# A change to a kernel

A Trainium2 kernel in raw Bass. Each change is traced through the code before it is run; then its result is given, and at the end why.

## The inputs

From the reference program:

~~~python
D_MODEL = 1024
BATCH = 1
SEQ = 512
DEPTH = 2
DEC_BATCH = 8
DEC_SEQ = 8
PAST_LEN = 2048
PAGE_SIZE = 128
N_HEADS = 16
KV_HEADS = 4
GROUP = N_HEADS // KV_HEADS
HEAD_DIM = 64
Q_DIM = N_HEADS * HEAD_DIM
KV_DIM = KV_HEADS * HEAD_DIM
QKV_DIM = Q_DIM + 2 * KV_DIM
WINDOW = 128
BLOCK = 128
ROPE_THETA = 10000.0
SSM_GROUP_CH = 16
SSM_GROUPS = D_MODEL // SSM_GROUP_CH
SSM_STATE = 64
N_EXPERT_GROUPS = 4
EXPERTS_PER_GROUP = 8
N_EXPERTS = N_EXPERT_GROUPS * EXPERTS_PER_GROUP
TOP_K = 2
EXPERT_FF = 128
N_ATTN_LAYERS = (DEPTH + 1) // 2
N_SSM_LAYERS = DEPTH // 2
NORM_EPS = 1e-5
F32 = jnp.float32
kernel_name = 'hybrid_swa_sink_s5_hmoe_step'
~~~

The reference program's inputs, by name, type and shape:

~~~text
x_prompt: float32 [1, 512, 1024]
x_sample: float32 [8, 8, 1024]
cache_k: float32 [1, 8, 128, 4, 64]
cache_v: float32 [1, 8, 128, 4, 64]
state_ssm_re: float32 [1, 8, 64, 64]
state_ssm_im: float32 [1, 8, 64, 64]
norm_mix: float32 [2, 1024]
norm_ffn: float32 [2, 1024]
norm_final: float32 [1024]
attn_w_qkv: float32 [1, 1024, 1536]
attn_b_qkv: float32 [1, 1536]
attn_w_o: float32 [1, 1024, 1024]
attn_b_o: float32 [1, 1024]
attn_sinks: float32 [1, 16]
ssm_a_re: float32 [1, 64, 64]
ssm_a_im: float32 [1, 64, 64]
ssm_log_dt: float32 [1, 64]
ssm_b_re: float32 [1, 64, 64, 16]
ssm_b_im: float32 [1, 64, 64, 16]
ssm_c_re: float32 [1, 64, 16, 64]
ssm_c_im: float32 [1, 64, 16, 64]
ssm_d: float32 [1, 1024]
ssm_w_glu_a: float32 [1, 1024, 1024]
ssm_w_glu_b: float32 [1, 1024, 1024]
moe_w_router_group: float32 [2, 1024, 4]
moe_b_router_group: float32 [2, 4]
moe_w_router_expert: float32 [2, 1024, 32]
moe_b_router_expert: float32 [2, 32]
moe_w_gate: float32 [2, 32, 1024, 128]
moe_w_up: float32 [2, 32, 1024, 128]
moe_w_down: float32 [2, 32, 128, 1024]
~~~

## The kernel

This version passes the check below. Parts that the changes do not touch are left out, as marked.

~~~python
import math
from contextlib import ExitStack
import numpy as np
import concourse.bass as bass
from concourse import mybir
FP = mybir.dt.float32
I32 = mybir.dt.int32
U32 = mybir.dt.uint32
ALU = mybir.AluOpType
ACT = mybir.ActivationFunctionType
AX = mybir.AxisListType
P = 128
D = 1024
SEQ = 512
NSEQ, DSEQ = 8, 8
NTOK = SEQ + NSEQ * DSEQ
NT = 5
ROWS = [P, P, P, P, NSEQ * DSEQ]
PAST = 2048
NH, KVH, HD = 16, 4, 64
GRP = NH // KVH
QD, KVD = NH * HD, KVH * HD
QKV = QD + 2 * KVD
NBLK = SEQ // P
SCALE = HD ** -0.5
BIG = 1.0e30
EPS = 1e-5
KC = D // P
NG, EPG = 4, 8
NE = NG * EPG
FF = 128
CAP = 64
PAIRS = NE // 2
ROUNDS = PAIRS // 2
OVT = (2 * NTOK - 1) // CAP
OVP = (OVT + 1) // 2
NPAIR = PAIRS + OVP
NONE = 8192.0
NGR, CH, ST = 64, 16, 64
GP = NGR // 2
L = 8
NCH = NTOK // L
PCH = SEQ // L
BP = 4
NB = GP // BP
TAPS = BP * 9 * CH
ROT_AT = 2 * TAPS
RHO_AT = ROT_AT + 2 * BP * PCH
BLK_F = RHO_AT + BP * PCH
IN_F = 2 * GP * CH + 2 * 9 * GP
RS = 4
XS = 4
NS = 3
RW = 3072
def bc(ap, shape):
    return ap.to_broadcast(shape)
def build(nc, x_prompt, x_sample, cache_k, cache_v, st_re, st_im, norm_mix, norm_ffn, norm_final,
# ... lines 58 to 61 left out
    with ctx:
        def sem(name):
            return ctx.enter_context(nc.semaphore(name))
        def sb(name, shape, dt=FP):
            return ctx.enter_context(nc.sbuf_tensor(name, shape, dt))
        X = sb("X", [P, NT, D])
        XNT = sb("XNT", [P, NT * D + KC * NTOK])
        XN = XNT[:, 0:NT * D].rearrange("p (t d) -> p t d", t=NT)
        XT = XNT[:, NT * D:].rearrange("p (c t) -> p c t", c=KC)
        RING = sb("RING", [P, RS, RW])
        IDENT = sb("IDENT", [P, P])
        UPPER = sb("UPPER", [P, P])
        ONES = sb("ONES", [P, P])
        GAM = sb("GAM", [P, D])
        SS = sb("SS", [P, 5, NT])
        RSTD = sb("RSTD", [P, 5, NT])
        IOTA = sb("IOTA", [P, P])
        TOKID = sb("TOKID", [P, NT, 2])
        E64 = sb("E64", [P, 32])
        PIDX = sb("PIDX", [P, 1], I32)
        PMOD = sb("PMOD", [P, 2])
        PMI = sb("PMI", [P, 2], I32)
        EPSC = sb("EPSC", [P, 1])
        ROT = sb("ROT", [P, 3, GP])
        DCOL = sb("DCOL", [P, 2, GP])[96:96 + CH]
        OVR = sb("OVR", [P, 2, 1 + 2 * OVP], I32)
        PH_F = 24192
        PH = sb("PH", [P, PH_F])
        class Area:
            def __init__(self, base=0):
                self.at = base
            def take(self, n, parts=P):
                v = PH[0:parts, self.at:self.at + n]
                self.at += n
                assert self.at <= PH_F, self.at
                return v
        PSUM = ctx.enter_context(nc.psum_tensor("PSUM", [P, 8, 512], FP))
        def bank(i, n=1):
            return PSUM[:, i:i + n, :]
        xn_d = [nc.dram_tensor("xn_scratch", (NTOK, D), FP).ap()] * 2
        y_d = [nc.dram_tensor("y_scratch", (2 * NTOK, D), FP).ap()] * 2
        blk_d = nc.dram_tensor("block_scratch", (NB, P, BLK_F), FP).ap()
        in_d = nc.dram_tensor("input_scratch", (P, IN_F), FP).ap()
        XBASE = PH_F - XS * RW
        ZER = PH[:, PH_F - D:PH_F]
        def slot(k):
            if k >= RS + XS:
                return XNT[:, (k - RS - XS) * RW:(k - RS - XS + 1) * RW]
            return RING[:, k, :] if k < RS else PH[:, XBASE + (k - RS) * RW:XBASE + (k - RS + 1) * RW]
        IOI = ZER[:, 0:P].bitcast(I32)
        a = Area()
        QT = a.take(KC * SEQ).rearrange("p (c t) -> p c t", c=KC)
        QTS = a.take(NH * 64, 64).rearrange("p (s n) -> p s n", s=NSEQ)
        OT = PH[:, 0:KC * NTOK].rearrange("p (c t) -> p c t", c=KC)
        KT = a.take(KVH * SEQ).rearrange("p (h t) -> p h t", h=KVH)
        KTS = a.take(KVH * 64, 64).rearrange("p (h t) -> p h t", h=KVH)
        V = a.take(NT * KVD).rearrange("p (t n) -> p t n", t=NT)
        VC = a.take(NSEQ * KVD).rearrange("p (s n) -> p s n", s=NSEQ)
        BQKV = a.take(QKV)
        MPCUR = a.take(2 * P)
        MPREV, MCUR = MPCUR[:, 0:P], MPCUR[:, P:2 * P]
        MSC = a.take(P)
        MSN = a.take(120)
        SINK = a.take(NH)
        SINKS = a.take(1)
        SM = a.take(64)
        CS = a.take(NT * 64).rearrange("p (t n) -> p t n", t=NT)
        BO = PH[:, KC * NTOK:KC * NTOK + D]
        at0 = a.at
        QR = a.take(QD + KVD)
        TA = a.take(QD + KVD)
        TB = a.take(QD + KVD)
        QO = a.take(2 * QD).rearrange("p (b n) -> p b n", b=2)
        KD = a.take(2 * 512).rearrange("p (b n) -> p b n", b=2)
        CK = a.take(NSEQ * KVD).rearrange("p (s n) -> p s n", s=NSEQ)
        CT = a.take(2 * GP * CH).rearrange("p (r g c) -> p r g c", r=2, g=GP)
        PW = a.take(2 * 9 * GP).rearrange("p (r k g) -> p r k g", r=2, k=9)
        CF = a.take(2 * GP).rearrange("p (r g) -> p r g", r=2)
        PT1, PT2 = [a.take(4 * GP).rearrange("p (k g) -> p k g", k=4) for _ in range(2)]
        XNF = XN.rearrange("p t d -> p (t d)")
        NAT = XNF[0:32, 0:24 * P].rearrange("p (k n) -> p k n", k=24)
        CL = XNF[:, 24 * P:40 * P].rearrange("p (k n) -> p k n", k=16)
        VQ = XNF[:, 0:4 * TAPS].rearrange("p (b r n) -> p b r n", b=2, r=2)
        VT1, VT2 = XNF[:, 4 * TAPS:5 * TAPS], XNF[:, 5 * TAPS:6 * TAPS]
        at_b = 6 * TAPS
        BBI = XNF[:, at_b:at_b + 2 * GP * CH].rearrange("p (r g c) -> p r g c", r=2, g=GP)
        BBQ = XNF[:, 0:2 * GP * CH].rearrange("p (r g c) -> p r g c", r=2, g=GP)
        at_b += 2 * GP * CH
        PWRQ = XNF[:, at_b:at_b + 2 * 9 * GP].rearrange("p (r k g) -> p r k g", r=2, k=9)
# ... lines 151 to 153 left out
        SB_ = a.take(2 * 1024).rearrange("p (b n) -> p b n", b=2)
        PT = a.take(2 * 1024).rearrange("p (b n) -> p b n", b=2)
        OD = CK[:, 0:4, 0:P]
        KCT = XT[0:64, :, :].rearrange("p c t -> p (c t)")[:, 0:NSEQ * KVH * P].rearrange(
            "p (s h k) -> p s h k", s=NSEQ, h=KVH)
        O = XN
        a = Area(KC * NTOK + D)
        HG = GP // 2
        ER = a.take(2 * HG * PCH).rearrange("p (r g j) -> p r g j", r=2, g=HG)
        ET1, ET2 = [a.take(HG * PCH // 2) for _ in range(2)]
        RHO = a.take(HG * PCH).rearrange("p (g j) -> p g j", g=HG)
        EP = a.take(6 * 2 * GP).rearrange("p (n r g) -> p n r g", n=6, r=2)
        ES = a.take(3 * GP).rearrange("p (k g) -> p k g", k=3)
        EQ = a.take(2 * 2 * GP).rearrange("p (b r g) -> p b r g", b=2, r=2)
        assert a.at <= XBASE - (KC + 1) * 36
        a = Area(XBASE - (KC + 1) * 36)
        WR = a.take(KC * 36).rearrange("p (c n) -> p c n", c=KC)
        BR = a.take(36)
        a = Area()
        LG = a.take(NT * 36).rearrange("p (t n) -> p t n", t=NT)
# ... lines 174 to 176 left out
        GIF = a.take(NT)
        GOH = a.take(NT * 4).rearrange("p (t n) -> p t n", t=NT)
        GE = a.take(NT * 4).rearrange("p (t n) -> p t n", t=NT)
        GV = a.take(NT)
        EM = a.take(NT * 32).rearrange("p (t n) -> p t n", t=NT)
        EV8 = a.take(NT * 8).rearrange("p (t n) -> p t n", t=NT)
        EI8 = a.take(NT * 8).bitcast(U32).rearrange("p (t n) -> p t n", t=NT)
        EIF = a.take(NT * 2).rearrange("p (t n) -> p t n", t=NT)
        EX = a.take(NT)
        CW = a.take(NT * 2).rearrange("p (t n) -> p t n", t=NT)
        EOH = a.take(NT * 2 * 32).rearrange("p (t k n) -> p t k n", t=NT, k=2)
        ET = a.take(NT * 2 * 32).rearrange("p (t k n) -> p t k n", t=NT, k=2)
        MM = a.take(NT * 32).rearrange("p (t n) -> p t n", t=NT)
        RK = a.take(NT * 32).rearrange("p (t n) -> p t n", t=NT)
        CNT = a.take((NT + 1) * 32).rearrange("p (t n) -> p t n", t=NT + 1)
        OVN = a.take(32)
        OVI = a.take(32)
        OVE = a.take(32)
        OVM = a.take(32)
        SLM = a.take(NT * 32).rearrange("p (t n) -> p t n", t=NT)
        OVB = a.take(32)
        SL = a.take(NT * 2).rearrange("p (t n) -> p t n", t=NT)
        SLI = a.take(NT * 2).bitcast(I32).rearrange("p (t n) -> p t n", t=NT)
        SMOD = a.take(NT * 2).rearrange("p (t n) -> p t n", t=NT)
        SDIV = a.take(NT * 2).rearrange("p (t n) -> p t n", t=NT)
        SMI = a.take(NT * 2).bitcast(I32).rearrange("p (t n) -> p t n", t=NT)
        SDI = a.take(NT * 2).bitcast(I32).rearrange("p (t n) -> p t n", t=NT)
        OVNI = a.take(32).bitcast(I32)
        IDX = a.take(NPAIR).bitcast(I32)
        IDXS = a.take(NPAIR).bitcast(I32)
        IDXB = a.take(2).bitcast(I32)
        LSV = a.take(3 * NPAIR).rearrange("p (a n) -> p a n", a=3)
        EIDF = a.take(2 * OVP)
        NPF = a.take(2)
        XG = a.take(2 * D).rearrange("p (b n) -> p b n", b=2)
        XGT = a.take(2 * D).rearrange("p (b c t) -> p b c t", b=2, c=KC)
        YG0 = PH[:, a.at - 4 * D:a.at].rearrange("p (b n) -> p b n", b=4)
        SG = a.take(2 * FF).rearrange("p (b f) -> p b f", b=2)
        HTM = a.take(2 * FF).rearrange("p (b f) -> p b f", b=2)
        HID = a.take(2 * P).rearrange("p (b m t) -> p b m t", b=2, m=2)
        yb_at = a.at
        YB = a.take(2 * D).rearrange("p (b n) -> p b n", b=2)
# ... lines 219 to 222 left out
        EIDT = ET.rearrange("p t k n -> p (t k n)")
        assert a.at <= yb_at + 2 * D
        XTF = XT.rearrange("p c t -> p (c t)")
        YG1 = XTF[:, 0:4 * D].rearrange("p (b n) -> p b n", b=4)
        YG = [(YG0 if t < 2 else YG1)[:, 2 * (t % 2):2 * (t % 2) + 2, :] for t in range(4)]
        RF = RING.rearrange("p k n -> p (k n)")
        AL = RF[0:NCH, 0:L * D].rearrange("p (s d) -> p s d", s=L)
        Z = AL
        SIN_ = RF[0:64, L * D:L * D + D].rearrange("p (s n) -> p s n", s=NSEQ)
        WT1 = RF[:, L * D:L * D + 2 * BP * P]
        U = XN.rearrange("p t d -> p (t d)")[:, 0:NGR * NCH].rearrange("p (g c) -> p g c", g=NGR)
        a = Area(XBASE + 2 * RW)
        WSB = a.take(2 * 2 * BP * P).rearrange("p (b r g n) -> p b r g n", b=2, r=2, g=BP)
        WT0 = a.take(2 * BP * P)
        INS = a.take(IN_F)
        BB = INS[:, 0:2 * GP * CH].rearrange("p (r g c) -> p r g c", r=2, g=GP)
        PWR = INS[:, 2 * GP * CH:].rearrange("p (r k g) -> p r k g", r=2, k=9)
        TW1, TW2 = a.take(BP * P), a.take(BP * P)
        WT = [v.rearrange("p (r g n) -> p r g n", r=2, g=BP) for v in (WT0, WT1)]
        a = Area()
        TT = a.take(3 * 2 * BP * P).rearrange("p (b w g n) -> p b w g n", b=3, w=2, g=BP)
        GL_SG = PH[:, 0:2 * 512].rearrange("p (b n) -> p b n", b=2)
        GL_T = PH[:, 1024:1024 + 512]
        kp = a.take(2 * 2 * BP * 240)
        KP = [kp[96:96 + CH, 2 * BP * 240 * b:2 * BP * 240 * (b + 1)].rearrange("p (w g n) -> p w g n", w=2, g=BP) for b in range(2)]
        UA = kp[0:NCH, 0:2 * 8 * L * CH].rearrange("p (b g n) -> p b g n", b=2, g=8)
        HB = a.take(2 * 2 * BP * (NCH + 1)).rearrange("p (b r g n) -> p b r g n", b=2, r=2, g=BP)
        at1 = a.at
        SR1, SR2, SG_, SS_ = [a.take(2 * BP * PCH).rearrange("p (r g j) -> p r g j", r=2, g=BP) for _ in range(4)]
        SOUTS = PH[:, at1:at1 + 4 * P].rearrange("p (k n) -> p k n", k=4)
        SOUT = PH[0:32, at1 + 4 * P:at1 + 6 * P].rearrange("p (r n) -> p r n", r=2)
        HS = XTF[:, 4 * D:4 * D + 2 * GP * NSEQ].rearrange("p (r g s) -> p r g s", r=2, g=GP)
        HO = a.take(2 * GP * NSEQ).rearrange("p (r s g) -> p r s g", r=2, s=NSEQ)
        HF = a.take(2 * GP).rearrange("p (r g) -> p r g", r=2)
        EYE = a.take(CH)[96:96 + CH]
        DTMP = a.take(2 * BP * CH)[96:96 + CH].rearrange("p (w g c) -> p w g c", w=2, g=BP)
        assert a.at <= XBASE - (KC + 1) * 36, a.at
        s = {}
        def S(name):
            if name not in s:
                s[name] = sem(name)
            return s[name]
        phase = S("phase_done")
        NENG = 4
        def end_phase(eng, n):
            eng.drain().then_inc(phase, 1)
            eng.wait_ge(phase, NENG * n)
        class Chain:
            def __init__(self, eng, name):
                self.eng, self.sem, self.n = eng, S(name), 0
            def __call__(self, ins):
                self.n += 1
                ins.then_inc(self.sem, 1)
                self.eng.wait_ge(self.sem, self.n)
        LOADS = [1] * 4 + [1] * 3 + [2] * NE + [1] * NB + [2] * 6 + [2] * NE
        Q_QKV, Q_WO, Q_M0, Q_SSM, Q_GLU, Q_M1 = 0, 4, 7, 7 + NE, 7 + NE + NB, 13 + NE + NB
        Q_M = [Q_M0, Q_M1]
        ORDER0, ORDER1 = [3, 4, 5, 6, 7, 0, 1, 2, 10, 8, 9], [1, 2, 7, 6, 5, 3, 4, 0, 10, 8, 9]
        SLOT = ([0, 1, 2, 3] + [0, 1, 2] + [ORDER0[e % len(ORDER0)] for e in range(NE)]
                + [3, 4, 5, 3, 4, 5, 3, 4] + [7, 6, 5, 3, 4, 0]
                + [ORDER1[e % len(ORDER1)] for e in range(NE)])
        OV_SLOTS = [0, 1]
        def full(q):
            return 16 * sum(LOADS[j] for j in range(q + 1) if SLOT[j] == SLOT[q])
        DF = 6
        def down_full(layer, i):
            return 32 * (sum(1 for j in range(PAIRS) if j % DF == i % DF) * layer + i // DF + 1)
        def freed(q):
            return 1 + max([j for j in range(q) if SLOT[j] == SLOT[q]], default=-1)
        def toeplitz_wait(eng, k):
            eng.wait_ge(S(f"toeplitz{k % 3}"), 16 * L * (k // 3 + 1))
        def router_load(queue, layer):
            queue.dma_start(WR[:, :, 0:4], w_rg[layer].rearrange("(c p) n -> p c n", p=P)).then_inc(S("router_in"), 16)
            queue.dma_start(WR[:, :, 4:36], w_re[layer].rearrange("(c p) n -> p c n", p=P)).then_inc(S("router_in"), 16)
            queue.dma_start(BR[:, 0:4], b_rg[layer:layer + 1, :].to_broadcast([P, 4])).then_inc(S("router_in"), 16)
            queue.dma_start(BR[:, 4:36], b_re_r[layer:layer + 1, :].to_broadcast([P, 32])).then_inc(S("router_in"), 16)
# ... lines 299 to 304 left out
            def ring_load(q, pieces):
                if freed(q):
                    sp.wait_ge(S("ring_free"), freed(q))
                assert len(pieces) == LOADS[q]
                for dst, src in pieces:
                    sp.dma_start(dst, src).then_inc(S(f"ring_full{SLOT[q]}"), 16)
# ... lines 311 to 339 left out
            def room(q, part):
                j = freed(q) - 1
                for layer in range(2):
                    if Q_M[layer] <= j < Q_M[layer] + NE:
                        sp.wait_ge(S("expert_out" if part else "gate_up"), PAIRS * layer + (j - Q_M[layer]) // 2 + 1)
                        return
                sp.wait_ge(S("ring_free"), j + 1)
# ... lines 347 to 386 left out
            def rows_back(layer):
                sp.wait_ge(S("all_stored"), layer + 1)
                for t in range(NT):
                    if t >= 4:
                        sp.wait_ge(S("yg_used"), layer * 2 * NT + 2 * (t - 3))
                    sp.dma_start(YG[t % 4][0:ROWS[t], :, :],
                                 y_d[layer].rearrange("(k n) d -> n k d", k=2)[t * P:t * P + ROWS[t]]
                                 ).then_inc(S(f"yg_full{t % 4}"), 16)
# ... lines 395 to 440 left out
        def _(pool):
# ... lines 442 to 475 left out
            def square(out, x):
                pool.tensor_tensor(ES[:, 0, :], x[0], x[0], ALU.mult)
                pool.tensor_tensor(ES[:, 1, :], x[1], x[1], ALU.mult)
                ch(pool.tensor_tensor(ES[:, 2, :], x[0], x[1], ALU.mult))
                pool.tensor_tensor(out[0], ES[:, 0, :], ES[:, 1, :], ALU.subtract)
                ch(pool.tensor_tensor(out[1], ES[:, 2, :], ES[:, 2, :], ALU.add))
# ... lines 482 to 522 left out
                def gather(i):
                    if i >= 2:
                        pool.wait_ge(S("xg_transposed"), n0 + i - 1)
                    pool.indirect_dma_start(
                        out=XG[:, i % 2, :], out_offset=None, in_=xn_d[layer],
                        in_offset=bass.IndirectOffsetOnAxis(ap=IDX[:, i:i + 1], axis=0),
                        bounds_check=NTOK - 1, oob_is_err=False,
                    ).then_inc(S(f"xg_full{i % 2}"), 16)
                def scatter(i):
                    pool.wait_ge(S("yb_act"), n0 + i + 1)
                    pool.wait_ge(S("yb_dve"), n0 + i + 1)
                    pool.indirect_dma_start(
                        out=y_d[layer], out_offset=bass.IndirectOffsetOnAxis(ap=IDXS[:, i:i + 1], axis=0),
                        in_=YB[:, i % 2, :], in_offset=None, bounds_check=2 * NTOK - 1, oob_is_err=False,
                    ).then_inc(S(f"y_stored{i % 2}"), 16)
# ... lines 538 to 577 left out
            def w_block(k):
                g0 = BP * k
                pw = [bc(PWR[:, r, 0:L, g0:g0 + BP].rearrange("p k g -> p g k").unsqueeze(3), [P, BP, L, CH]) for r in range(2)]
                bv = [bc(BB[:, r, g0:g0 + BP, :].unsqueeze(2), [P, BP, L, CH]) for r in range(2)]
                t1, t2 = [v.rearrange("p (g s c) -> p g s c", g=BP, s=L) for v in (TW1, TW2)]
                o = [WSB[:, k % 2, r].rearrange("p g (s c) -> p g s c", s=L) for r in range(2)]
# ... lines 584 to 593 left out
            def u_gather(k):
                if k >= 2:
                    pool.wait_ge(S("u_transposed"), k - 1)
                pool.tensor_copy(UA[:, k % 2].rearrange("p g (s c) -> p g s c", s=L),
                                 AL[:, :, 8 * CH * k:8 * CH * (k + 1)].rearrange("p s (g c) -> p g s c", g=8)
                                 ).then_inc(S("u_gathered"), 1)
# ... lines 600 to 608 left out
        def norm_act(act, n, t):
            if n == 0:
                act.wait_ge(S(f"x_in{t}"), 16)
            else:
                act.wait_ge(S("x_updated"), NT * (n - 1) + t + 1)
            r = ROWS[t]
            nc.scalar.activation(XN[0:r, t, :], X[0:r, t, :], ACT.Square,
                                 accum_out=SS[0:r, n, t:t + 1]).then_inc(S("squares"), 1)
            act.wait_ge(S("squares"), NT * n + t + 1)
            nc.scalar.activation(RSTD[0:r, n, t:t + 1], SS[0:r, n, t:t + 1], ACT.Sqrt, bias=EPSC[0:r, :],
                                 scale=1.0 / D).then_inc(S("roots"), 1)
        TBASE = {0: 0, 1: NT, 3: 2 * NT}
        XT_BANKS = {0: (0, 2), 1: (0,), 3: (4,)}
        LOGIT_BANK = [2, 6]
        def xt_bank(n, t):
            return XT_BANKS[n][t % len(XT_BANKS[n])]
        def xt_act(act, n, t):
            act.wait_ge(S("x_transposed"), TBASE[n] + t + 1)
            r = ROWS[t]
            nc.scalar.activation(XT[:, :, t * P:t * P + r], bank(xt_bank(n, t), 2).rearrange(
                "p b (c t) -> p (b c) t", c=4)[:, :, 0:r], ACT.Copy).then_inc(S("xt_ready"), 1)
        def norm_dve(dve, ch, n, t):
            dve.wait_ge(S("roots"), NT * n + t + 1)
            r = ROWS[t]
            ch(nc.vector.reciprocal(RSTD[0:r, n, t:t + 1], RSTD[0:r, n, t:t + 1]))
            if t == 0:
                dve.wait_ge(S("gamma_in"), 16 * (n + 1))
            nc.vector.scalar_tensor_tensor(out=XN[0:r, t, :], in0=X[0:r, t, :], scalar=RSTD[0:r, n, t:t + 1],
                                           in1=GAM[0:r, :], op0=ALU.mult, op1=ALU.mult).then_inc(S("xn_done"), 1)
        def xt_pe(pe, n, t):
            pe.wait_ge(S("xn_done"), NT * n + t + 1)
            if n == 0 and t == 0:
                pe.wait_ge(S("ident_ready"), 1)
            k = len(XT_BANKS[n])
            if t >= k:
                pe.wait_ge(S("xt_ready"), TBASE[n] + t - k + 1)
            r = ROWS[t]
            for c in range(KC):
                last = nc.tensor.transpose(PSUM[:, xt_bank(n, t) + c // 4, (c % 4) * P:(c % 4) * P + r],
                                           XN[0:r, t, c * P:(c + 1) * P], IDENT[0:r, 0:r])
            last.then_inc(S("x_transposed"), 1)
        def logits_pe(pe, layer, t):
            if t == 0:
                pe.wait_ge(S("router_in"), 64 * (layer + 1))
            pe.wait_ge(S("xt_ready"), TBASE[1 + 2 * layer] + t + 1)
            for c in range(KC):
                last = nc.tensor.matmul(PSUM[0:ROWS[t], LOGIT_BANK[layer], t * 36:(t + 1) * 36],
                                        XT[:, c, t * P:t * P + ROWS[t]], WR[:, c, :], start=(c == 0), stop=(c == KC - 1))
            if t == NT - 1:
                last.then_inc(S("logits"), 1)
        def xt_and_store(act, layer, t):
            xt_act(act, 1 + 2 * layer, t)
            act.dma_start(xn_d[layer][t * P:t * P + ROWS[t], :], XN[0:ROWS[t], t, :]
                          ).then_inc(S(f"xn_stored{layer}"), 16)
        def gamma_load(act, n):
            src = [norm_mix[0:1, :], norm_ffn[0:1, :], norm_mix[1:2, :], norm_ffn[1:2, :],
                   norm_final.rearrange("(o d) -> o d", o=1)][n]
            if n:
                act.wait_ge(S("xn_done"), NT * n)
            act.dma_start(GAM[:, :], src.to_broadcast([P, D])).then_inc(S("gamma_in"), 16)
        UNITS = [("p", b, h) for b in range(NBLK) for h in range(KVH)] + [("s", 0, 0), ("s", 1, 0)]
        NU = len(UNITS)
        def width(u):
            kind, b, _ = u
            return 192 if kind == "s" else (P if b == 0 else 2 * P)
        def scores_ps(i, w):
            return bank(2 * (i % 2), 2).rearrange("p b (g k) -> p (b g) k", g=2)[:, :, 0:w]
        def scores_sb(i, w):
            return SB_[:, i % 2, :].rearrange("p (g k) -> p g k", g=4)[:, :, 0:w]
        @block.scalar
        def _(act):
# ... lines 680 to 708 left out
            act.wait_ge(S("par_transposed"), 1)
            nc.scalar.activation(PW[:, :, 1, :], PSUM[:, 6, 0:64].rearrange("p (r g) -> p r g", r=2), ACT.Copy)
            nc.scalar.activation(CF, PSUM[:, 6, 64:128].rearrange("p (r g) -> p r g", r=2), ACT.Copy)
            nc.scalar.activation(ROT[:, :, :], PSUM[:, 6, 128:224].rearrange("p (k g) -> p k g", k=3), ACT.Copy)
            nc.scalar.activation(DCOL, PSUM[0:CH, 6, 224:288].rearrange("p (w g) -> p w g", w=2), ACT.Copy
                                 ).then_inc(S("par_ready"), 1)
            for i in range(4):
                act.wait_ge(S("c_transposed"), i + 1)
                for r in range(2):
                    ps = PSUM[:, 7 - i % 2, r * 256:(r + 1) * 256].rearrange("p (g w c) -> p g w c", w=2, c=CH)
                    for w in range(2):
                        ins = nc.scalar.activation(CT[64 * w:64 * w + 64, r, 8 * i:8 * i + 8, :],
                                                   ps[64 * w:64 * w + 64, :, w, :], ACT.Copy, scale=1.0 - 2.0 * r)
                ins.then_inc(S("c_ready"), 1)
            for t in range(NT):
                act.wait_ge(S("qk_transposed"), t + 1)
                if t < 4:
                    nc.scalar.activation(QT[:, 0:4, t * P:(t + 1) * P], PSUM[:, 6, :].rearrange("p (c t) -> p c t", c=4),
                                         ACT.Copy)
                    nc.scalar.activation(QT[:, 4:8, t * P:(t + 1) * P], PSUM[:, 7, :].rearrange("p (c t) -> p c t", c=4),
                                         ACT.Copy).then_inc(S("qt_ready"), 1)
                    act.wait_ge(S("k_transposed"), t + 1)
                    nc.scalar.activation(KT[:, :, t * P:(t + 1) * P], PSUM[:, 6, :].rearrange("p (c t) -> p c t", c=4),
                                         ACT.Copy).then_inc(S("kt_ready"), 1)
                else:
                    nc.scalar.activation(QTS.rearrange("p s (h t) -> p h s t", h=NH),
                                         PSUM[0:64, 6:8, :].rearrange("p b (c s t) -> p (b c) s t", s=NSEQ, t=DSEQ),
                                         ACT.Copy).then_inc(S("qt_ready"), 1)
                    act.wait_ge(S("k_transposed"), t + 1)
                    nc.scalar.activation(KTS, PSUM[0:64, 6, 0:256].rearrange("p (c t) -> p c t", t=64),
                                         ACT.Copy).then_inc(S("kt_ready"), 1)
                if t == 3:
                    act.wait_ge(S("rotated"), 4)
# ... lines 742 to 746 left out
            for i in range(NSEQ):
                act.wait_ge(S("ck_transposed"), i + 1)
                nc.scalar.activation(KCT[:, i, :, :], PSUM[0:64, 4 + i % 2, :].rearrange("p (h k) -> p h k", h=KVH),
                                     ACT.Copy).then_inc(S("kct_ready"), 1)
            def exps(i):
                act.wait_ge(S("scores_masked"), i + 1)
                sc = scores_sb(i, width(UNITS[i]))
                par = 4 * (i % 2)
                nc.scalar.activation(SM[:, 48 + par:52 + par], SM[:, 8 + par:12 + par], ACT.Exp)
                for g in range(4):
                    ins = nc.scalar.activation(sc[:, g, :], sc[:, g, :], ACT.Exp, bias=SM[:, 36 + par + g:37 + par + g],
                                               accum_out=SM[:, 16 + par + g:17 + par + g])
                ins.then_inc(S("probs"), 1)
            def pt_evac(i):
# ... lines 761 to 763 left out
                if UNITS[i][0] == "p" and UNITS[i][1] == 0:
                    nc.scalar.activation(PT[:, i % 2, 512:1024].rearrange("p (g h q) -> p g h q", g=2, h=2)[:, :, 0, :],
                                         PSUM[:, 5, :].rearrange("p (g h q) -> p g h q", g=2, h=2)[:, :, 0, :],
                                         ACT.Copy).then_inc(S("pt_ready_act"), 1)
                elif UNITS[i][0] == "p":
                    nc.scalar.activation(PT[:, i % 2, 512:1024], PSUM[:, 5, :], ACT.Copy).then_inc(S("pt_ready_act"), 1)
                else:
                    v = PT[:, i % 2, 512:1024].rearrange("p (g h q) -> p g h q", g=2, h=2)
                    ps = PSUM[:, 5, :].rearrange("p (g h q) -> p g h q", g=2, h=2)
                    nc.scalar.activation(v[:, :, 0, :], ps[:, :, 0, :], ACT.Copy)
                    nc.scalar.activation(v[0:64, :, 1, :], ps[0:64, :, 1, :], ACT.Copy).then_inc(S("pt_ready_act"), 1)
            exps(0)
            for i in range(NU):
# ... lines 777 to 782 left out
            for t in range(4):
                act.wait_ge(S("o_transposed"), t + 1)
                nc.scalar.activation(OT[:, :, t * P:(t + 1) * P], bank(2 * (t % 2), 2).rearrange(
                    "p b (c t) -> p (b c) t", c=4), ACT.Copy).then_inc(S("ot_ready"), 1)
            for t in range(NT):
                norm_act(act, 1, t)
# ... lines 789 to 792 left out
            def moe(layer, ph):
# ... lines 794 to 800 left out
                def tokens_out(i):
                    act.wait_ge(S("xg_transposed"), n0 + i + 1)
                    if i >= 2:
                        act.wait_ge(S("gate_up"), n0 + i - 1)
                    nc.scalar.activation(XGT[:, i % 2, :, :], bank(0, 2).rearrange("p b (c t) -> p (b c) t", c=4),
                                         ACT.Copy).then_inc(S("xgt_ready"), 1)
                def gates(i):
                    act.wait_ge(S("gate_up"), n0 + i + 1)
                    nc.scalar.activation(SG[:, i % 2, :], PSUM[:, 2 + i % 2, 0:FF], ACT.Silu).then_inc(S("silu_ready"), 1)
                def expert_rows(i):
                    b = i % 2
                    act.wait_ge(S("expert_out"), n0 + i + 1)
                    if i >= 2:
                        act.wait_ge(S(f"y_stored{b}"), 16 * (ROUNDS * layer + i // 2))
                    nc.scalar.activation(YB[:, b, 512:1024], PSUM[:, 4 + 2 * b + 1, :], ACT.Copy).then_inc(S("yb_act"), 1)
                tokens_out(0)
                for i in range(PAIRS):
# ... lines 818 to 828 left out
                with act.If(n > 0):
                    with act.Fori(0, OVP) as j:
                        with act.If(j < n):
                            act.wait_ge(S("ov_pe"), (before + j) * 4 + 1)
                            nc.scalar.activation(XGT[:, 0, :, :], bank(0, 2).rearrange("p b (c t) -> p (b c) t", c=4),
                                                 ACT.Copy).then_inc(S("ov_act"), 1)
                            act.wait_ge(S("ov_pe"), (before + j) * 4 + 2)
                            nc.scalar.activation(SG[:, 0, :], PSUM[:, 2, 0:FF], ACT.Silu).then_inc(S("ov_act"), 1)
                            act.wait_ge(S("ov_pe"), (before + j) * 4 + 4)
                            nc.scalar.activation(YB[:, 0, :], bank(4, 2).rearrange("p b n -> p (b n)"), ACT.Copy
                                                 ).then_inc(S("ov_act"), 1)
                if layer == 0:
                    act.wait_ge(S("st_transposed"), 1)
                    nc.scalar.activation(HS.rearrange("p r g s -> p r s g"),
                                         PSUM[:, 0:2, 0:NSEQ * GP].rearrange("p r (s g) -> p r s g", s=NSEQ), ACT.Copy
                                         ).then_inc(S("hs_in"), 1)
                for t in range(NT):
# ... lines 846 to 848 left out
            for k in range(NB + 3):
                if k < NB:
                    act.wait_ge(S("w_transposed"), k + 1)
                    if k >= 2:
                        act.wait_ge(S("g_done"), k - 1)
                    nc.scalar.activation(WT[k % 2].rearrange("p r g n -> p r (g n)"), bank(2, 2), ACT.Copy
                                         ).then_inc(S("wt_ready"), 1)
                    act.wait_ge(S("u_transposed"), k + 1)
                    ut = PSUM[:, 0:2, :].rearrange("p b (g c) -> p (b g) c", g=4)
                    uk = U[:, 8 * k:8 * k + 8, :]
                    nc.scalar.activation(uk[:, :, NSEQ:].rearrange("p g (t j) -> p g t j", t=4),
                                         ut[:, :, 0:PCH].rearrange("p g (j t) -> p g t j", t=4), ACT.Copy)
                    nc.scalar.activation(uk[:, :, 0:NSEQ], ut[:, :, PCH:NCH], ACT.Copy).then_inc(S("u_ready"), 1)
                if 2 <= k < NB + 2:
                    act.wait_ge(S("y_ssm"), k - 1)
                    act.wait_ge(S("u_gathered"), k - 1)
                    for w in range(2):
                        zv = Z.rearrange("p t (g w c) -> p g w t c", w=2, c=CH)[:, BP * (k - 2):BP * (k - 1), w, :, :]
                        ins = nc.scalar.activation(zv, PSUM[0:NCH, 6 + w, :].rearrange(
                            "p (g t c) -> p g t c", g=BP, c=CH), ACT.Gelu_apprx_tanh)
                    ins.then_inc(S("z_ready"), 1)
                if k < NB:
                    nc.scalar.activation(HB[:, k % 2, :, :, 0:NSEQ], HS[:, :, BP * k:BP * k + BP, :], ACT.Copy
                                         ).then_inc(S("hs_ready"), 1)
                    act.wait_ge(S("taps"), k + 1)
                    if k >= 2:
                        toeplitz_wait(act, k - 2)
                    for g in range(BP):
                        ins = nc.scalar.activation(KP[k % 2][:, :, g, 112:240],
                                                   PSUM[32 * g:32 * g + CH, 2:4, 0:P], ACT.Copy)
                    ins.then_inc(S("kp_ready"), 1)
                    if 3 <= k + 1 < NB:
                        q = Q_SSM + k + 1
                        act.wait_ge(S("ring_free"), freed(q))
                        act.dma_start(slot(SLOT[q])[:, 0:BLK_F], blk_d[k + 1]).then_inc(S(f"ring_full{SLOT[q]}"), 16)
                if k >= 3:
                    act.wait_ge(S("z_transposed"), k - 2)
                    for n0, n1, c0 in ((NSEQ, NCH, 0), (0, NSEQ, SEQ)):
                        ins = nc.scalar.activation(
                            XT[:, k - 3, c0:c0 + L * (n1 - n0)].rearrange("p (n b s) -> p b s n", b=2, s=4),
                            PSUM[:, 0:2, 0:4 * NCH].rearrange("p b (s n) -> p b s n", s=4)[:, :, :, n0:n1], ACT.Copy)
                    ins.then_inc(S("zt_ready"), 1)
            act.wait_ge(S("h_transposed"), 1)
            nc.scalar.activation(SOUTS, PSUM[:, 4, :].rearrange("p (k n) -> p k n", k=4), ACT.Copy).then_inc(S("h_copied"), 1)
            nc.scalar.activation(SOUT, PSUM[0:32, 5, 0:2 * P].rearrange("p (r n) -> p r n", r=2), ACT.Copy).then_inc(S("h_copied"), 1)
            act.wait_ge(S("h_copied"), 2)
            for r, (dp, ds) in enumerate(((hr_p, hr_s), (hi_p, hi_s))):
                act.dma_start(dp[0, 0].rearrange("(g w) p -> g (w p)", w=2), SOUT[:, r, :]).then_inc(S("h_out"), 16)
                for h in range(2):
                    act.dma_start(ds[0, 4 * h:4 * h + 4].rearrange("s (g w) p -> (s g) (w p)", w=2), SOUTS[:, 2 * r + h, :]
                                  ).then_inc(S("h_out"), 16)
            gamma_load(act, 3)
            for n in range(2):
                for t in range(NT):
# ... lines 903 to 918 left out
        def _(dve):
            ch = Chain(dve, "dve_chain")
            ve = nc.vector
            def cmul(o, x, y, t1, t2, sub_im=False):
                ve.tensor_tensor(t1, x[0], y[0], ALU.mult)
                ch(ve.tensor_tensor(t2, x[1], y[1], ALU.mult))
                ch(ve.tensor_tensor(o[0], t1, t2, ALU.subtract))
                ve.tensor_tensor(t1, x[0], y[1], ALU.mult)
                ch(ve.tensor_tensor(t2, x[1], y[0], ALU.mult))
                ch(ve.tensor_tensor(o[1], t1, t2, ALU.add))
            def angles():
                N = [NAT[:, k, :] for k in range(24)]
                TWO_PI = 2 * math.pi
                C1 = 6.28125
                C2 = TWO_PI - C1
                MAGIC = 12582912.0
# ... lines 935 to 966 left out
            def powers():
                dve.wait_ge(S("par_ready"), 1)
                ve.memset(PW[:, 0, 0, :], 1.0)
                ch(ve.memset(PW[:, 1, 0, :], 0.0))
                for lo, hi, by in ((1, 2, 1), (1, 3, 2), (1, 5, 4)):
                    n = hi - lo
                    x = [PW[:, r, lo:hi, :] for r in range(2)]
                    y = [bc(PW[:, r, by:by + 1, :], [P, n, GP]) for r in range(2)]
                    o = [PW[:, r, lo + by:hi + by, :] for r in range(2)]
                    cmul(o, x, y, PT1[:, 0:n, :], PT2[:, 0:n, :])
# ... lines 977 to 994 left out
            def inputs():
                dve.wait_ge(S("b_in"), 16 * 4)
                for k in range(8):
                    ve.tensor_copy(PWRQ[:, :, k, :], PW[:, :, 7 - k, :])
                ve.tensor_copy(PWRQ[:, :, 8, :], PW[:, :, 8, :])
                for b in range(2):
                    dve.wait_ge(S(f"v_out{b}"), 16 * NB // 2)
                cf = [bc(CF[:, r, :].unsqueeze(2), [P, GP, CH]) for r in range(2)]
                t1, t2 = [v[:, 0:GP * CH].rearrange("p (g c) -> p g c", g=GP) for v in (VT1, VT2)]
                cmul([BBQ[:, r] for r in range(2)], cf, [BBI[:, r] for r in range(2)], t1, t2)
                dve.sem_inc(S("bb_ready"), 1)
# ... lines 1006 to 1058 left out
            def sink_of(i):
                kind, b, h = UNITS[i]
                if kind == "s":
                    return bc(SINKS, [P, 4])
                return SINK[:, 4 * h:4 * h + 4].rearrange("p (g w) -> p w g", w=2)
# ... lines 1064 to 1088 left out
            def denominators(i):
                par = 4 * (i % 2)
                dve.wait_ge(S("probs"), i + 1)
                if i:
                    dve.wait_ge(S("denominator"), i)
                ch(ve.tensor_tensor(SM[:, 32:36], SM[:, 16 + par:20 + par], SM[:, 48 + par:52 + par], ALU.add))
                ve.reciprocal(SM[:, 24 + par:28 + par], SM[:, 32:36]).then_inc(S("denominator"), 1)
            def pt_evac(i):
                dve.wait_ge(S("p_transposed"), i + 1)
                v = PT[:, i % 2, 0:512].rearrange("p (g h q) -> p g h q", g=2, h=2)
                ps = PSUM[:, 4, :].rearrange("p (g h q) -> p g h q", g=2, h=2)
                if UNITS[i][0] == "p" and UNITS[i][1] == 0:
                    ve.tensor_copy(v[:, :, 0, :], ps[:, :, 0, :]).then_inc(S("pt_ready_dve"), 1)
                elif UNITS[i][0] == "p":
                    ve.tensor_copy(PT[:, i % 2, 0:512], PSUM[:, 4, :]).then_inc(S("pt_ready_dve"), 1)
                else:
                    ve.tensor_copy(v[:, :, 0, :], ps[:, :, 0, :])
                    ve.tensor_copy(v[0:64, :, 1, :], ps[0:64, :, 1, :]).then_inc(S("pt_ready_dve"), 1)
# ... lines 1107 to 1122 left out
            def od_evac(b):
                dve.wait_ge(S("od_transposed"), b + 1)
                ps = PSUM[:, b, :].rearrange("p (s h t) -> p s h t", s=4, h=NH)
                for w in range(2):
                    for j in range(4):
                        col = SEQ + (4 * b + j) * 8
                        ins = ve.tensor_copy(OT[64 * w:64 * w + 64, :, col:col + 8],
                                             ps[64 * w:64 * w + 64, j, :, :].rearrange("p (c w) t -> p c w t", w=2)[:, :, w, :])
                ins.then_inc(S("ots_ready"), 1)
# ... lines 1132 to 1250 left out
                def expert_rows(i):
                    b = i % 2
                    dve.wait_ge(S("expert_out"), n0 + i + 1)
                    if i >= 2:
                        dve.wait_ge(S(f"y_stored{b}"), 16 * (ROUNDS * layer + i // 2))
                    ve.tensor_copy(YB[:, b, 0:512], PSUM[:, 4 + 2 * b, :]).then_inc(S("yb_dve"), 1)
# ... lines 1257 to 1300 left out
            for k in range(NB):
# ... lines 1302 to 1328 left out
                ch(ve.tensor_tensor(DTMP, bc(EYE.unsqueeze(1).unsqueeze(1), [CH, 2, BP, CH]),
                                    bc(DCOL[:, :, gs].unsqueeze(3), [CH, 2, BP, CH]), ALU.mult))
                dve.wait_ge(S("kp_ready"), k + 1)
                v = KP[k % 2][:, :, :, 112:128]
                ve.tensor_tensor(v, v, DTMP, ALU.add).then_inc(S("taps_ready"), 1)
# ... lines 1334 to 1349 left out
        def _(pe):
            te = nc.tensor
            def ring_wait(q):
                pe.wait_ge(S(f"ring_full{SLOT[q]}"), full(q))
# ... lines 1354 to 1356 left out
            def c_transposed(i):
                pe.wait_ge(S("c_doubled"), 1)
                if i == 1:
                    pe.wait_ge(S("par_ready"), 1)
                if i >= 2:
                    pe.wait_ge(S("c_ready"), i - 1)
                for r in range(2):
                    for kk in range(2):
                        last = te.transpose(PSUM[:, 7 - i % 2, (2 * r + kk) * P:(2 * r + kk + 1) * P],
                                            CL[:, 8 * r + 2 * i + kk, :], IDENT[:, :])
                last.then_inc(S("c_transposed"), 1)
            def between(t, pair):
                if t == 1 and pair[0][2] == 0:
                    c_transposed(1)
                    c_transposed(2)
                if t == 1 and pair[0][2] == 512:
                    c_transposed(3)
# ... lines 1374 to 1570 left out
                def gather_transposed(i):
                    pe.wait_ge(S(f"xg_full{i % 2}"), 16 * (ROUNDS * layer + i // 2 + 1))
                    if i:
                        pe.wait_ge(S("xgt_ready"), n0 + i)
                    xg = XG[:, i % 2, :].rearrange("t (p c) -> t c p", c=KC)
                    for c in range(KC):
                        last = te.transpose(PSUM[:, c // 4, (c % 4) * P:(c % 4 + 1) * P], xg[:, c, :], IDENT[:, :])
                    last.then_inc(S("xg_transposed"), 1)
# ... lines 1579 to 1591 left out
                def hidden_transposed(i):
                    pe.wait_ge(S("hidden_ready"), n0 + i + 1)
                    te.transpose(PSUM[:, 2 + i % 2, 256:256 + P], HTM[:, i % 2, :], IDENT[:, :]
                                 ).then_inc(S("hidden_transposed"), 1)
# ... lines 1596 to 1608 left out
                def release(i):
                    pe.wait_ge(S("expert_out"), n0 + i + 1)
                    pe.sem_inc(S("ring_free"), 2)
# ... lines 1612 to 1641 left out
                                    gu = areas[m][:, 0:2 * D].rearrange("p (w c f) -> p w c f", w=2, c=KC)
                                    last = te.matmul(PSUM[m * 64:(m + 1) * 64, 2, 0:2 * FF], XGT[:, 0, c, m * 64:(m + 1) * 64],
                                                     gu[:, :, c, :], start=(c == 0), stop=(c == KC - 1))
                            last.then_inc(S("ov_pe"), 1)
                            pe.wait_ge(S("ov_dve"), (before + j) * 2 + 1)
                            te.transpose(PSUM[:, 2, 256:256 + P], HTM[:, 0, :], IDENT[:, :]).then_inc(S("ov_pe"), 1)
                            pe.wait_ge(S("ov_dve"), (before + j) * 2 + 2)
                            for n_ in range(2):
                                for m in range(2):
                                    last = te.matmul(PSUM[m * 64:(m + 1) * 64, 4 + n_, :], HID[:, 0, m, :],
                                                     areas[m][:, 2 * D + n_ * 512:2 * D + (n_ + 1) * 512], start=True, stop=True)
                            last.then_inc(S("ov_pe"), 1)
                if layer == 0:
                    pe.wait_ge(S("st_in"), 32)
                    for r in range(2):
                        for i in range(NSEQ):
                            last = te.transpose(PSUM[:, r, i * 32:(i + 1) * 32],
                                                SIN_[32 * r:32 * r + 32, i, :], IDENT[32 * r:32 * r + 32, 32 * r:32 * r + 32])
                    last.then_inc(S("st_transposed"), 1)
                end_phase(pe, ph)
            moe(0, 4)
            def scan_inputs(k):
                pe.wait_ge(S("w_ready"), k + 1)
                if k:
                    pe.wait_ge(S("kp_ready"), k)
                for r in range(2):
                    for g in range(BP):
                        last = te.transpose(PSUM[:, 2 + r, g * P:(g + 1) * P], WSB[:, k % 2, r, g, :], IDENT[:, :])
                last.then_inc(S("w_transposed"), 1)
                pe.wait_ge(S("u_gathered"), k + 1)
                if k:
                    pe.wait_ge(S("u_ready"), k)
                if k >= 4:
                    pe.wait_ge(S("zt_ready"), k - 3)
                for g in range(8):
                    last = te.transpose(PSUM[:, g // 4, (g % 4) * P:(g % 4) * P + NCH], UA[:, k % 2, g],
                                        IDENT[0:NCH, 0:NCH])
                last.then_inc(S("u_transposed"), 1)
            def chunk_sums(k):
                pe.wait_ge(S("wt_ready"), k + 1)
                pe.wait_ge(S("u_ready"), k + 1)
                if k:
                    pe.wait_ge(S("g_read"), k)
                for r in range(2):
                    for g in range(BP):
                        for w in range(2):
                            last = te.matmul(PSUM[64 * w:64 * w + 64, 4 + r, g * NCH:(g + 1) * NCH],
                                             WT[k % 2][:, r, g, 64 * w:64 * w + 64], U[:, 2 * (BP * k + g) + w, :],
                                             start=True, stop=True)
                last.then_inc(S("g_done"), 1)
            def decay(k):
                v = slot(SLOT[Q_SSM + k])[:, 0:2 * TAPS].rearrange("p (r g n) -> p r g n", r=2, g=BP)
                return lambda r, w, g: v[64 * w:64 * w + 64, r, g, :]
            def taps(k):
                pe.wait_ge(S("ins_in"), 16)
                ring_wait(Q_SSM + k)
                v = decay(k)
                for r in range(2):
                    for g in range(BP):
                        for w in range(2):
                            last = te.matmul(PSUM[32 * g:32 * g + CH, 2 + w, 0:P], BB[64 * w:64 * w + 64, r, BP * k + g, :],
                                             v(r, w, g)[:, 0:P], start=(r == 0), stop=(r == 1))
                last.then_inc(S("taps"), 1)
            def outputs(k):
                toeplitz_wait(pe, k)
                pe.wait_ge(S("h_ready"), k + 1)
                pe.wait_ge(S("hs_ready"), k + 1)
                if k:
                    pe.wait_ge(S("z_ready"), k)
                v = decay(k)
                for g in range(BP):
                    pr = BP * k + g
                    for w in range(2):
                        te.matmul(PSUM[0:NCH, 6 + w, g * P:(g + 1) * P], U[:, 2 * pr + w, :], TT[:, k % 3, w, g, :],
                                  start=True, stop=False)
                    for r in range(2):
                        for w in range(2):
                            last = te.matmul(PSUM[0:NCH, 6 + w, g * P:(g + 1) * P],
                                             HB[64 * w:64 * w + 64, k % 2, r, g, 0:NCH], v(r, w, g)[:, CH:CH + P],
                                             start=False, stop=(r == 1))
                last.then_inc(S("y_ssm"), 1)
            def mixed_transposed(k):
                pe.wait_ge(S("z_ready"), k + 1)
                pe.wait_ge(S("u_ready"), min(k + 4, NB))
                if k:
                    pe.wait_ge(S("zt_ready"), k)
                for t in range(L):
                    last = te.transpose(PSUM[:, t // 4, (t % 4) * NCH:(t % 4 + 1) * NCH], Z[:, t, k * P:(k + 1) * P],
                                        IDENT[0:NCH, 0:NCH])
                last.then_inc(S("z_transposed"), 1)
            for k in range(NB + 3):
                if k < NB:
                    scan_inputs(k)
                if 2 <= k < NB + 2:
                    outputs(k - 2)
                if k < NB:
                    chunk_sums(k)
                    taps(k)
                if 2 <= k < NB + 2:
                    pe.wait_ge(S("y_ssm"), k - 1)
                    pe.sem_inc(S("ring_free"), 1)
                if k == NB + 2:
                    for r in range(2):
                        for h in range(2):
                            te.transpose(PSUM[:, 4, (2 * r + h) * P:(2 * r + h + 1) * P],
                                         HO[:, r, 4 * h:4 * h + 4, :].rearrange("p s g -> p (s g)"), IDENT[:, :])
                    for r in range(2):
                        last = te.transpose(PSUM[0:32, 5, r * P:(r + 1) * P], HF[:, r, :], IDENT[:, :])
                    last.then_inc(S("h_transposed"), 1)
                if k >= 3:
                    mixed_transposed(k - 3)
            pe.wait_ge(S("zt_ready"), NB)
            for n in range(2):
                for t in range(NT):
                    i = n * NT + t
                    r = ROWS[t]
                    if i >= 2:
                        pe.wait_ge(S("glu_added"), i - 1)
                    for pair in ([[0], [1]] if t < 4 else [[0, 1]]):
                        for c in range(KC):
                            q = Q_GLU + 3 * n + c // 3
                            if t == 0 and pair[0] == 0 and c % 3 == 0:
# ... lines 1764 to 1781 left out
_INS = ["x_prompt", "x_sample", "cache_k", "cache_v", "state_ssm_re", "state_ssm_im", "norm_mix", "norm_ffn",
# ... lines 1783 to 1786 left out
_OUTS = [(1, SEQ, D), (NSEQ, DSEQ, D), (1, 1, P, KVH, HD), (1, NSEQ, P, KVH, HD), (1, 1, P, KVH, HD),
         (1, NSEQ, P, KVH, HD), (1, 1, NGR, ST), (1, NSEQ, NGR, ST), (1, 1, NGR, ST), (1, NSEQ, NGR, ST)]
def rotary_table():
    pos = np.concatenate([np.arange(SEQ), np.tile(PAST + np.arange(DSEQ), NSEQ)]).astype(np.float32)
    half = HD // 2
    inv = (1.0 / (np.float32(10000.0) ** (np.arange(half, dtype=np.float32) * np.float32(2.0 / HD)))).astype(np.float32)
    ang = (pos[:, None] * inv[None, :]).astype(np.float32)
    return np.concatenate([np.cos(ang), np.sin(ang)], axis=1).astype(np.float32)
def kernel(**inputs):
# ... lines 1796 to 1799 left out
    for name in _INS:
        arr = np.ascontiguousarray(inputs[name])
        arrays[f"in_{name}"] = arr
        args.append(nc.dram_tensor(f"in_{name}", arr.shape, mybir.dt.from_np(arr.dtype), kind="ExternalInput").ap())
    tab = rotary_table()
    arrays["in_rotary"] = tab
    args.append(nc.dram_tensor("in_rotary", tab.shape, FP, kind="ExternalInput").ap())
    for i, shape in enumerate(_OUTS):
        args.append(nc.dram_tensor(f"out_{i}", shape, FP, kind="ExternalOutput").ap())
# ... lines 1809 to 1812 left out
~~~

## The check

Each version is built for the chip and then run in the instruction-level simulator with its race detector on. The run must end, and the outputs must be finite and agree with the reference within bounds. A version can fail by a data race, a semaphore race, a deadlock, NaN or inf, wrong values, a read of memory that it has not written, or a refusal by the build. The simulator fills memory that was never written with NaN and refuses most reads of bytes that still belong to an earlier tile. The race detector takes semaphore waits and drains, with what follows from them, as order. Queue order serves between TensorE's matmuls and transposes, except in the row-tile case below; on another engine it does not order a compute instruction's write after an earlier compute instruction's read, whatever the distance. It also counts as data races, when nothing orders them, two engines on one PSUM bank and 32-partition quadrant, reads included; two matmuls from different row tiles of one tiling mode into one bank and quadrant; and two Pool instructions in which different Q7 cores both read or both write the same 16 partitions, the cores being counted from each operand's start partition. A wait on an engine's compute instruction covers its earlier compute instructions. Most reads of SBUF or PSUM bytes last written under another tensor's name are refused, padding included.

## Change 1, to the kernel above

~~~diff
--- before.py
+++ after.py
@@ -875,7 +875,7 @@
                         toeplitz_wait(act, k - 2)
                     for g in range(BP):
                         ins = nc.scalar.activation(KP[k % 2][:, :, g, 112:240],
-                                                   PSUM[32 * g:32 * g + CH, 2:4, 0:P], ACT.Copy)
+                                                   PSUM[32 * g:32 * g + CH, 4:6, 512 - P:512], ACT.Copy)
                     ins.then_inc(S("kp_ready"), 1)
                     if 3 <= k + 1 < NB:
                         q = Q_SSM + k + 1
@@ -1663,7 +1663,7 @@
             def scan_inputs(k):
                 pe.wait_ge(S("w_ready"), k + 1)
                 if k:
-                    pe.wait_ge(S("kp_ready"), k)
+                    pe.wait_ge(S("wt_ready"), k)
                 for r in range(2):
                     for g in range(BP):
                         last = te.transpose(PSUM[:, 2 + r, g * P:(g + 1) * P], WSB[:, k % 2, r, g, :], IDENT[:, :])
@@ -1695,11 +1695,13 @@
             def taps(k):
                 pe.wait_ge(S("ins_in"), 16)
                 ring_wait(Q_SSM + k)
+                if k:
+                    pe.wait_ge(S("kp_ready"), k)
                 v = decay(k)
                 for r in range(2):
                     for g in range(BP):
                         for w in range(2):
-                            last = te.matmul(PSUM[32 * g:32 * g + CH, 2 + w, 0:P], BB[64 * w:64 * w + 64, r, BP * k + g, :],
+                            last = te.matmul(PSUM[32 * g:32 * g + CH, 4 + w, 512 - P:512], BB[64 * w:64 * w + 64, r, BP * k + g, :],
                                              v(r, w, g)[:, 0:P], start=(r == 0), stop=(r == 1))
                 last.then_inc(S("taps"), 1)
             def outputs(k):
~~~

### Trace

1. The diff, hunk by hunk.
- Hunk 1 (ACT): the `KP` copy reads `PSUM[32g:32g+16, 4:6, 384:512]` instead of banks 2:4, columns 0:128. It sits behind `taps` and signals `kp_ready`.
- Hunk 2 (PE, `scan_inputs`): the wait before the transposes into banks 2, 3 becomes `wt_ready >= k` instead of `kp_ready >= k`.
- Hunk 3 (PE, `taps`): adds `kp_ready >= k` for k > 0 and moves the matmul output to bank `4 + w`, columns 384:512.

2. Banks 2, 3. They now have one writer in the loop, `scan_inputs`, and one reader, the `WT` copy from `bank(2, 2)`, which does `.then_inc(S("wt_ready"), 1)`. At k=1 the wait is 1, met by the copy of trip 0. At k=4 it is 4, met by trip 3, and at k=7 it is 7, met by trip 6. The previous read is complete before each overwrite.

3. Can the new waits deadlock? `taps(k)` waits for `kp_ready >= k`. ACT trip k-1 raises it after `taps >= k`, `y_ssm >= k-2` and `z_transposed`. PE issued all of those in trip k-1 or earlier. The old code waited for the same count earlier in the trip, so no cycle is added. `wt_ready >= k` was already waited for in `chunk_sums(k-1)`.

4. Did the removed `kp_ready` wait order anything else? Banks 0, 1 keep `u_ready >= k` and `zt_ready >= k-3`. Banks 6, 7 keep `z_ready`. `WT` keeps `g_done`. Those stay closed by their own lines.

5. Columns in banks 4, 5. `chunk_sums` writes `PSUM[64w:64w+64, 4 + r, g*NCH:(g+1)*NCH]`. NCH = 576/8 = 72, so columns 0:288 on all 128 partitions. `taps` writes 384:512, so no byte overlaps. The ACT copy reads exactly the 16 partitions and 128 columns that `taps` wrote, and the shape [16, 2, 128] matches `KP[...][:, :, g, 112:240]`. PSUM is a legal ACT source.

6. Written-bits. `taps` uses `start=(r == 0)` once per bank 4+w and quadrant g, and r=1 accumulates. Eight starts hit eight distinct bank-quadrant pairs. The bits of the chunk sums are cleared, but their data stay, and those matmuls are `start=True, stop=True`. The values survive.

7. Does `taps(k)` share banks with a reader of the chunk sums? `chunk_sums` ends with `last.then_inc(S("g_done"), 1)` and waits `g_read >= k` before overwriting, so another engine reads banks 4, 5 between `g_done` and `g_read`. The printed ACT loop has no such read and raises no `g_read`. The Trainium skill page "PSUM — Partial Sum Buffer" states that GpSimd and DMA cannot reach PSUM, which leaves DVE. The reading lines fall in the DVE loop's omitted lines 1302 to 1328 and are not guessed at.

8. Trip k=0 on PE. `chunk_sums(0)` raises `g_done` to 1. `taps(0)` waits only `ins_in >= 16` and `ring_wait(Q_SSM)`; `if k:` skips the new wait. It then writes banks 4, 5 in all four quadrants. The reader is released by `g_done`, and no printed wait in `taps` names `g_read`. The same page states that two engines on one bank and quadrant collide even at disjoint columns, and the check counts this as a race. At k=4 the wait `kp_ready >= 4` concerns ACT's trip 3, not DVE's read of sums 4. At k=7 the picture is identical. PE's write and DVE's read are unordered on every trip.

9. Row tiles on PE. `chunk_sums` contracts over all 128 partitions of `WT`. `taps` uses 64-row tiles at partition 64w, each w in its own bank. The modes differ and the w tiles stay apart, as the loop's `4 + w` shows.

10. The ACT read against its neighbours. The copy at trip k waits `taps >= k+1` and reads banks 4, 5. DVE's read of sums k may run at the same time; the printed DVE wait `kp_ready >= k+1` stands at the end of the printed part of its trip, before the `KP` add. `chunk_sums(k+1)` then writes banks 4, 5 after `wt_ready >= k+2`. ACT raises that count with the `WT` copy of trip k+1, which follows the `KP` copy of trip k, so this pair is covered.

11. The tail. At k = NB+2 = 10 the transposes write banks 4, 5. PE has passed `z_ready >= 7` in `outputs(7)`; that count comes from ACT trip 8, after the `KP` copy of trip 7. The last read is therefore ordered.

12. Weighing. No build refusal, deadlock or unwritten read is expected. The first fault should be the bank conflict of step 8 at k=0, PE's `taps` write against DVE's read of banks 4, 5, with no semaphore between them on any schedule. ACT against DVE in step 10 ranks second. The forecast is a data race.

Verdict before the run: it fails with a data race (chance of passing: 4 in 100).

### Result

The version failed with a data race.

~~~text
PsumBankConflict: PSUM bank conflict (core 0): DVE READ(PSUM) and the earlier PE WRITE(PSUM) both use PSUM bank 4, partitions 0-31, and nothing orders them: the earlier instruction is PE instruction #1458 and engine DVE is only synchronized with PE instructions through #1449.
Prior Instruction I-6227 :  PE Matmult out=[dt.float32@PSUM_set+2432:[[4096, 16], [1, 128]]] in=[dt.float32@RING_set+9792:[[12288, 64], [1, 128]], dt.float32@PH_set+21632:[[24192, 64], [1, 16]]] start_tensor_calc=False stop_tensor_calc=True tile_size=(64, 32) tile_position=(0, 0) 
Current Instruction I-3620 : DVE TensorTensor wait:S[g_done]>=1 out=[dt.float32@PH_set+8080:[[24192, 128], [1, 512]]] in=[dt.float32@PSUM_set+2056:[[4096, 128], [512, 2], [72, 4], [1, 64]], dt.float32@RING_set+10368:[[12288, 128], [0, 2], [1, 256]]] op=AluOpType.mult 
~~~

## Trying a fix

Step 8 found it. PE #1458 is the ninth `taps(0)` matmul, bank 4 at column 384 (2432); the DVE multiply reads bank 4 from column 8 (2056) after only `g_done>=1`, hence #1449. `taps(k)` must wait for `g_read >= k + 1`, which also orders the ACT copy.

~~~diff
--- before.py
+++ after.py
@@ -1695,4 +1695,5 @@
             def taps(k):
                 pe.wait_ge(S("ins_in"), 16)
+                pe.wait_ge(S("g_read"), k + 1)
                 ring_wait(Q_SSM + k)
                 if k:
~~~

With `g_read >= k + 1`, `taps(k)` and then the `KP` copy follow DVE's reads of sums k, while `wt_ready` keeps `chunk_sums(k+1)` behind that copy. The new risk is a cycle: DVE would hang if `g_read` were raised only after its `kp_ready >= k + 1`. The count matches the existing wait in `chunk_sums`, and the reads likely stand in the lines left out before that wait. A pass is expected. Chance of passing: 87 in 100.

The patched version passed the check.

The run confirms that the patched version passes the check, not run on a chip; it ended, so `g_read` comes without `kp_ready >= k + 1`, as the try guessed from left-out lines. The patch cures the fault and keeps the move, but gives up the overlap of `taps(k)` with DVE's reads. No other place needs mending; `kp_ready >= k` in `taps` is redundant after `wt_ready >= k + 1` in `chunk_sums(k)`.

## Why change 1 failed

The deciding rule, from the Trainium skill, "PSUM — Partial Sum Buffer": two engines must not use one bank and quadrant unordered, whatever the columns. That page reports a collision error and mostly wrong read data, so a run on the chip goes wrong too when the accesses overlap in time. Before the change `taps` wrote banks 2, 3, and `chunk_sums` waited `g_read >= k`.

The trace in hindsight. Step 8 decided it. It rested on step 7, which inferred a DVE reader by elimination from `g_done` and `g_read`, since the reading lines are left out; the message confirms that reader.

Step 3 is false in "ACT trip k-1 raises it after ... `z_transposed`": in that trip the wait follows the `kp_ready` increment, and the one preceding it, from k = 5 on, is trip k-2's, count k-4. The no-deadlock conclusion stands.

Step 8's "every trip" is shown by the failing run for k=0 only. Step 10's second fault, ACT's `KP` copy against DVE's read of banks 4, 5, also rests on left-out lines and was not reported. In the patched version the copy follows `taps`, and so `g_read >= k + 1`; the pass is in line with that.

To carry over. When a matmul output moves into free columns of a PSUM bank already in use, list every other read and write of that bank and quadrant. Against the new write, and against the new evacuation, each one that runs on a different engine must be ordered by a semaphore wait, a drain or what follows from them, because disjoint columns give no protection.
